# A change to a kernel

A Trainium2 kernel in Tile. Each change is traced through the code before it is run; then its result is given, and at the end why.

## The inputs

From the reference program:

~~~python
D_MODEL = 1024
BATCH = 1
SEQ = 1024
DEPTH = 2
EPS = 1e-6
ROPE_THETA = 10000.0
MASK_VALUE = -1e30
DN_HEADS = 4
DN_DK = 128
DN_DV = 128
DN_CONV = 4
DN_CHUNK = 64
SC_CHANNELS = 512
SC_CONV = 3
HG_HEADS = 4
HG_DK = 128
HG_DV = 128
HG_CHUNK = 64
SWA_PATTERNS = ((128, 1), (512, 4), (2048, 16))
SWA_HEADS = 4
SWA_DH = 128
FFN_HIDDEN = -(-8 * D_MODEL // (3 * 256)) * 256
DN_W = DN_HEADS * DN_DK
DN_VW = DN_HEADS * DN_DV
AB_SPLITS = (2 * DN_W + DN_VW, DN_VW, DN_HEADS, DN_HEADS, SC_CHANNELS, SC_CHANNELS, SC_CHANNELS)
AB_IN = sum(AB_SPLITS)
AB_OUT = DN_VW + SC_CHANNELS
HG_W = HG_HEADS * HG_DK
HG_VW = HG_HEADS * HG_DV
SWA_W = len(SWA_PATTERNS) * SWA_HEADS * SWA_DH
CD_SPLITS = (HG_W, HG_W, HG_VW, HG_VW, SWA_W, SWA_W, SWA_W)
CD_IN = sum(CD_SPLITS)
CD_OUT = HG_VW + SWA_HEADS * SWA_DH
N_EVEN = (DEPTH + 1) // 2
N_ODD = DEPTH // 2
kernel_name = 'hybrid_deltanet_shortconv_hgrn2_dilated_swa'
_drawn_inputs = setup_inputs
def setup_inputs(seed: int = 0) -> dict:
    key = jax.random.key(seed)
    keys = iter(jax.random.split(key, 24))
    f32 = jnp.float32
    def dense(shape, fan_in):
        return jax.random.normal(next(keys), shape, f32) * (fan_in ** -0.5)
    def gain(shape):
        return 1.0 + 0.02 * jax.random.normal(next(keys), shape, f32)
    x = jax.random.normal(next(keys), (BATCH, SEQ, D_MODEL), f32)
    norm_mix_g = gain((DEPTH, D_MODEL))
    norm_ffn_g = gain((DEPTH, D_MODEL))
    norm_final_g = gain((D_MODEL,))
    ab_w_in = dense((N_EVEN, D_MODEL, AB_IN), D_MODEL)
    dn_conv_w = dense((N_EVEN, DN_CONV, 2 * DN_W + DN_VW), DN_CONV)
    dn_a_log = jnp.log(jax.random.uniform(next(keys), (N_EVEN, DN_HEADS), f32, 1.0, 16.0))
    dt = jnp.exp(jax.random.uniform(next(keys), (N_EVEN, DN_HEADS), f32, math.log(1e-3), math.log(1e-1)))
    dn_dt_bias = dt + jnp.log(-jnp.expm1(-dt))
    dn_norm_g = gain((N_EVEN, DN_DV))
    sc_conv_w = dense((N_EVEN, SC_CONV, SC_CHANNELS), SC_CONV)
    ab_w_out = dense((N_EVEN, AB_OUT, D_MODEL), AB_OUT)
    cd_w_in = dense((N_ODD, D_MODEL, CD_IN), D_MODEL)
    hg_lower_bounds = 0.1 * jax.random.normal(next(keys), (N_ODD, HG_W), f32)
    hg_norm_g = gain((N_ODD, HG_DV))
    cd_w_out = dense((N_ODD, CD_OUT, D_MODEL), CD_OUT)
    ffn_w_gate = dense((DEPTH, D_MODEL, FFN_HIDDEN), D_MODEL)
    ffn_w_up = dense((DEPTH, D_MODEL, FFN_HIDDEN), D_MODEL)
    ffn_w_down = dense((DEPTH, FFN_HIDDEN, D_MODEL), FFN_HIDDEN)
    return {'x': x, 'norm_mix_g': norm_mix_g, 'norm_ffn_g': norm_ffn_g, 'norm_final_g': norm_final_g,
            'ab_w_in': ab_w_in, 'dn_conv_w': dn_conv_w, 'dn_a_log': dn_a_log, 'dn_dt_bias': dn_dt_bias,
            'dn_norm_g': dn_norm_g, 'sc_conv_w': sc_conv_w, 'ab_w_out': ab_w_out,
            'cd_w_in': cd_w_in, 'hg_lower_bounds': hg_lower_bounds, 'hg_norm_g': hg_norm_g,
            'cd_w_out': cd_w_out, 'ffn_w_gate': ffn_w_gate, 'ffn_w_up': ffn_w_up, 'ffn_w_down': ffn_w_down}
def setup_inputs(seed=0):
    import zlib
    import numpy as np
    out = dict(_drawn_inputs(seed))
    spreads = {}
    factors = {'norm_ffn_g': 3.262, 'norm_final_g': 2.998, 'dn_norm_g': 7.178, 'hg_norm_g': 8.0}
    for name, (base, spread) in spreads.items():
        noise = np.random.default_rng([zlib.crc32(name.encode()), seed]).standard_normal(out[name].shape)
        drawn = base * np.exp(spread * noise) if base else spread * noise
        out[name] = jnp.asarray(drawn.astype(out[name].dtype))
    for name, factor in factors.items():
        out[name] = (out[name] * factor).astype(out[name].dtype)
    return out
~~~

## The kernel

This version passes the check below. Parts that the changes do not touch are left out, as marked.

~~~python
from contextlib import ExitStack
import numpy as np
import concourse.bass as bass
import concourse.tile as tile
from concourse import mybir
from concourse._compat import with_exitstack
F32 = mybir.dt.float32
F32R = mybir.dt.float32r
I32 = mybir.dt.int32
AF = mybir.ActivationFunctionType
ALU = mybir.AluOpType
PSUM = bass.MemoryType.PSUM
DRAM = bass.MemoryType.DRAM
MULT, ADD, SUB, MAX, MIN = ALU.mult, ALU.add, ALU.subtract, ALU.max, ALU.min
# ... lines 15 to 40 left out
def hybrid_trunk_kernel(ctx: ExitStack, tc: tile.TileContext, x_t, w_all, w_down, w_ba, vecs, c_f, c_i, c_rope, out):
    nc = tc.nc
    V, S, G, T = nc.vector, nc.scalar, nc.gpsimd, nc.tensor
# ... lines 44 to 52 left out
    ring = ctx.enter_context(pool("ring", side="right"))
# ... lines 54 to 67 left out
    onec = const.tile([P, 8], F32, name="onec")
    V.memset(onec, 1.0)
# ... lines 70 to 80 left out
        return ring.tile([P, 2, DM], F32R, tag="w", name="w", bufs=4)
# ... lines 82 to 85 left out
            raw = ring.tile([P, DM], F32, tag="raw", name="raw", bufs=2)
# ... lines 87 to 108 left out
    class Trunk:
# ... lines 110 to 126 left out
        def piece(self, half, d, eng=None, cols=ALL, n=None):
# ... lines 128 to 139 left out
            else:
                (eng or G).tensor_tensor(a, a, q, op=ADD)
        def rms(self, half, cols=ALL, between=lambda: None):
# ... lines 143 to 155 left out
            G.tensor_tensor(r, v, mhalf[:, 0:n], op=ALU.pow)
# ... lines 157 to 188 left out
    class Up:
        early = False
        def __init__(self, layer, left):
# ... lines 192 to 197 left out
            self.x, self.y, self.z, self.u2, self.g1, self.c22 = {}, {}, {}, {}, {}, {}
# ... lines 199 to 202 left out
        def raw(self, kind, f, spare=False):
            t = self.left.tile([P, DM], F32, tag="spare", name="raw", bufs=1) if spare else \
                ring.tile([P, DM], F32, tag="raw", name="raw", bufs=2)
# ... lines 206 to 225 left out
        def sums(self, a, b):
            s = self.left.tile([P, DM], F32, tag="s", name="ws", bufs=1)
            G.tensor_tensor(s[:, HT:], b[:, :HT], b[:, HT:], op=ADD)
            G.tensor_tensor(s[:, :HT], s[:, HT:], a[:, :HT], op=SUB)
            return s
        def sums_late(self, a, b, s):
            G.tensor_tensor(b[:, :HT], a[:, :HT], b[:, :HT], op=SUB)
            G.tensor_tensor(a[:, HT:], a[:, HT:], s[:, :HT], op=SUB)
# ... lines 234 to 251 left out
        def snap(self, f):
            g = self.g1[f] = self.gate()
# ... lines 254 to 257 left out
        def gate11(self, f):
            S.activation(self.g1[f], self.g1[f], AF.Silu)
# ... lines 260 to 276 left out
        def add22(self, f):
            c = self.c22[f] = self.kept(f >= 3, "c22")
# ... lines 279 to 282 left out
        def end21(self, f, t4):
# ... lines 284 to 286 left out
            V.tensor_tensor(h, self.g1.pop(f), x, op=MULT)
            dma(self.hid[0, f], h)
            self.tiles[f] = [h]
        def end12(self, f, b22):
# ... lines 291 to 296 left out
            G.tensor_tensor(h, h, self.c22.pop(f), op=MULT)
# ... lines 298 to 406 left out
                return ring.tile([P, DM], F32, tag="raw", name="raw", bufs=2)
# ... lines 408 to 468 left out
        def turn(self, tr, row, b11, b21, hx, close, left, right):
# ... lines 470 to 477 left out
            u0, g0 = (ring.tile([P, DM], F32, tag="raw", name="raw", bufs=2) for _ in range(2))
# ... lines 479 to 491 left out
            sub(G, u0[:, :HT], g0[:, :HT], u0[:, :HT])
            sub(G, g0[:, HT:], g0[:, HT:], s[:, :HT])
# ... lines 494 to 513 left out
                    if c is lo:
                        between()
            def high(t, src, cs=(lo, hi)):
                for c in cs:
                    S.copy(t[0][:, c, :], src[:, c, :])
            def rest(t, src):
                for c in (lo, hi):
                    sub(V, t[1][:, c, :], src[:, c, :], t[0][:, c, :].bitcast(F32))
            tr.scale(1, row, pb, (0,))
            g = [self.snap(0)]
            low = self.prepared(0, u0, "s3", "a22")
            s = self.left.tile([P, DM], F32, tag="s", name="ws", bufs=1)
            sub(G, s[:, HT:], ga[:, HT:], sa[:, :HT])
            tr.scale(1, row, pb, (1, 2, 3))
            self.upper(a1)
            comb(t1, a0, a1, a0)
            low()
            u1 = self.raw("u", 1)
            tr.scale(1, row, pb, range(KH, KT))
            low = self.prepared(0, g0, None, "s4")
            low()
            u2 = self.raw("u", 2)
            sub(G, u1[:, :HT], ga[:, :HT], u1[:, :HT])
            rest(t1, a0)
            self.p5(0, t1, psm())
            self.p5(1, t1, psm())
            g.append(self.snap(1))
            comb(t2, a0, b1, a0)
            rest(t2, a0)
            self.add11(0, g[0])
            g.append(self.snap(2))
            high(b22, b1)
            V.tensor_tensor(sa[:, HT:], u2[:, :HT], u2[:, HT:], op=ADD)
            sub(V, sa[:, :HT], sa[:, HT:], w2[:, :HT])
            low = self.prepared(2, sa, "s2", "s1")
            sub(G, w2[:, HT:], w2[:, HT:], sa[:, :HT])
            sub(G, u2[:, :HT], w2[:, :HT], u2[:, :HT])
            self.p6(0, t2)
            comb(t3, a1, b1, a1, low)
            self.p6(1, t2)
            rest(t3, a1)
            self.p5(2, t1, psg())
            low = self.prepared(1, u1, "s3", "a22")
            comb(t4, b0, b0, a0, low)
            self.p6(2, t2)
            rest(t4, b0)
            rest(b22, b1)
            close()
            self.right = right("up")
            self.ends((ga, sa, s), u2, w2, g, t3, t4, b22)
            return b22, t3, t4
        def upper(self, b12):
            pass
        def ends(self, one, u2, w2, g, t3, t4, b22):
            s1 = one[2]
            us = [self.take()]
            self.first = [self.hidden()]
            self.p7(0, t3)
            self.add22(0)
            us.append(self.take())
            self.right.tile([P, 32], F32, name="pad")
            self.p7(1, t3)
            self.add22(1)
            self.add11(1, g[1])
            self.gate11(0)
            self.gate11(1)
            low = self.prepared(1, s1, None, "s4", us[0])
            low()
            low = self.prepared(2, u2, "s3", "a22", us[1])
            low()
            self.add11(2, g[2])
            self.part(2, w2, None, "s4")
            a, b = self.raw("g", 3), self.raw("u", 3)
            low = self.prepared(3, a, "a11", "a12")
            self.end(0, t4, b22)
            low()
            s = self.sums(a, b)
            self.w3 = a, b, s
            self.gate11(2)
            self.end(1, t4, b22)
# ... lines 594 to 601 stand in the diff
            self.qk = {f[1:]: dr.tile([2, P, 2, HT], F32, name=f"qk{i}") for i, f in enumerate(self.HEADS) if f[0] == "k"}
            self.bkq = {(h, half): dr.tile([3, P, HT], F32, name=f"bkq{h}{half}") for h in range(4) for half in range(2)}
            self.b12 = dr.tile([P, KH, HT], F32, name="b12")
            self.units = {f: {} for f in range(n)}
            self.x, self.y, self.z, self.u2, self.g1, self.c22 = {}, {}, {}, {}, {}, {}
            self.snaps = self.right = None
        def src(self, kind, f):
            f = self.HEADS[f]
            if f[0] == "k":
                return w_all[W_AT["cd", (16 if kind == "g" else 28) + f[1] * 4 + f[2]]]
            return w_all[W_AT["cd", (4 if kind == "g" else 0) + f[1]]]
        def upper(self, b12):
            dma(self.b12, b12)
        def bounds(self, hp):
            self.lb, self.omlb = hp.tile([P, 4], F32, name="lb"), hp.tile([P, 4], F32, name="omlb")
            es2 = hp.tile([P, 8], F32, name="lbe")
            e, s2 = es2[:, 0:4], es2[:, 4:8]
            raw = vec[:, R_LB:R_LB + 4]
            V.tensor_tensor(e, raw, raw, op=SUB)
            S.activation(e, e, AF.Exp)
            V.reciprocal(s2, e)
            V.tensor_tensor(e, e, s2, op=MULT)
            V.tensor_tensor(self.lb, e, e, op=SUB)
            V.tensor_scalar(self.omlb, self.lb, -1.0, 1.0, op0=MULT, op1=ADD)
        def turned(self):
            return self.right.tile([P, HT], F32, tag="r", name="r", bufs=2)
        def done(self, f, i, half, c, psum=False):
            kind = self.HEADS[f]
            if kind[0] == "k":
                return self.roped(self.qk[kind[1:]][i, :, half], kind[1], half, c, psum)
            if i == 0:
                return self.forget(self.bkq[kind[1], half], kind[1], c)
            return self.query(self.bkq[kind[1], half], c, psum)
        def roped(self, dst, p, half, c, psum):
            t = slice(half * HT, (half + 1) * HT)
            r = self.turned()
            S.copy(r[0:64], c[64:128])
            S.copy(r[64:128], c[0:64])
            G.tensor_tensor(r, r, self.rope[:, 1, t], op=MULT)
            V.tensor_tensor(c, c, self.rope[:, 0, t], op=MULT)
            yield
            if p == 0:
                d = r if psum else c
                V.tensor_tensor(d, c, r, op=ADD)
            else:
                n = (None, 4, 16)[p]
                d = self.scratch("d")
                V.tensor_tensor(d.rearrange("p (r i) -> p i r", r=n), c.rearrange("p (i r) -> p i r", r=n),
                                r.rearrange("p (i r) -> p i r", r=n), op=ADD)
            dma(dst, d)
# ... lines 652 to 660 stand in the diff
            G.tensor_tensor(d, r, c, op=MULT)
            yield
            S.activation(r, c, AF.Ln, scale=self.omlb[:, h:h + 1], bias=self.lb[:, h:h + 1])
            S.activation(d, d, AF.Copy, scale=self.omlb[:, h:h + 1])
            dma(dst[1], d)
            yield
            for j in range(4):
                t = slice(j * P, (j + 1) * P)
                V.tensor_tensor_scan(c[:, t], onec[:, 0:1].to_broadcast([P, P]), r[:, t], 0.0, op0=MULT, op1=ADD)
            dma(dst[0], c)
            yield
        def query(self, dst, c, psum):
            r = self.turned()
            S.activation(r, c, AF.Tanh, scale=0.5)
            yield
            d = r if psum else c
            V.scalar_tensor_tensor(d, r, 1.0, c, op0=ADD, op1=MULT)
            dma(dst[2], d)
            yield
        def add22(self, f):
            c = self.c22[f] = self.kept(f >= 2, "c22")
            S.copy(c, self.x[f])
            V.tensor_tensor(c, c, self.z[f], op=ADD)
        def row2(self, f, t4):
            x = self.x.pop(f)
            self.prod(x, f, "a22", t4, first=False)
            return self.done(f, 1, 0, x, True)
        def row1(self, f, b22):
            z = self.z.pop(f)
            self.prod(z, f, "s4", b22, first=False)
            del self.units[f]
            h = self.u2.pop(f)
            V.tensor_tensor(h, h, z, op=ADD)
            return self.done(f, 0, 1, h)
        def ends(self, one, u2, w2, g, t3, t4, b22):
            us = [self.take()]
            self.rope = self.right.tile([P, 2, T_LEN], F32, name="rope")
            dma(self.rope, c_rope)
            us.append(self.take())
            self.right.tile([P, 32], F32, name="pad")
            self.p7(0, t3)
            self.add22(0)
            self.p7(1, t3)
            self.add22(1)
            self.add11(1, g[1])
            low = self.prepared(1, one[2], None, "s4", us[0])
            low()
            g0 = self.done(0, 0, 0, self.g1.pop(0))
            next(g0)
            low = self.prepared(2, u2, "s3", "a22", us[1])
            low()
            self.add11(2, g[2])
            next(g0)
            self.part(2, w2, None, "s4")
            a, b = self.raw("g", 3), self.raw("u", 3)
            low = self.prepared(3, a, "a11", "a12")
            g1 = self.done(1, 0, 0, self.g1.pop(1))
            next(g1)
            x0 = self.row2(0, t4)
            low()
            next(g1)
            next(x0)
            s = self.sums(a, b)
            self.w3 = a, b, s
            z0 = self.row1(0, b22)
            next(x0)
            next(z0)
            c0 = self.done(0, 1, 1, self.c22.pop(0))
            x1 = self.row2(1, t4)
            next(z0)
            next(c0)
            next(x1)
# ... lines 733 to 739 stand in the diff
                b22, t3, t4 = self.turn(tr, row, b11, b21, hx, close, left, right)
            t1, t2 = self.t12
            n, self.tail = len(self.HEADS), iter(())
            with tc.manual_schedule(engines={E.PE, E.DVE, E.Activation, E.Pool, E.SP}):
                self.p7(2, t3)
                for f in range(3, n):
                    self.pair(f, n, b11, b21, b22, t1, t2, t3, t4)
            return [[b11, b21], [t1, b22]]
        def pair(self, f, count, b11, b21, b22, t1, t2, t3, t4):
            n = f + 1
            more = n < count
            self.p1(f, b11)
            self.add22(f - 1)
            c = self.done(f - 1, 1, 1, self.c22.pop(f - 1))
            if f == 3:
                a, b, s = self.w3
                self.sums_late(a, b, s)
                self.part_b(3, s)
            else:
                self.part_d(f, self.a)
            if more:
                an = self.raw("g", n, n % 3 == 1) if f == 3 else self.next
                if f > 3:
                    bn = self.raw("u", n, n % 3 == 2)
            else:
                low = [self.left.tile([P, DM], F32, tag=t, name="raw", bufs=1) for t in ("spare", "s")]
                for i, raw in enumerate(low):
                    dma(raw.rearrange("p (k t) -> p k t", k=2), self.b12[:, 2 * i:2 * i + 2])
                raws = [ring.tile([P, DM], F32, tag="raw", name="raw", bufs=2) for _ in range(2)]
                for i, raw in enumerate(raws):
                    dma(raw, w_all[W_AT["cd", 8 + i]])
            next(c)
            self.p2(f, b21, psm())
            g = self.snap(f)
            next(self.tail, None)
            if f == 3:
                bn = self.raw("u", n)
                self.part_c(3, b)
                self.part_d(3, a)
            next(c)
            self.add11(f, g)
            next(self.tail, None)
            if more:
                s = self.sums(an, bn)
            g = self.done(f, 0, 0, self.g1.pop(f))
            next(g)
            x = self.row2(f - 1, t4)
# ... lines 787 to 829 stand in the diff
            for raw in raws:
                self.first.append(unit())
                split(self.first[-1][:, 0, :], self.first[-1][:, 1, :], raw)
            next(z)
            next(z, None)
    def down(layer, up, tr, hx, hr, src, step, after):
        NK = NF // 2
        places = iter("hhxxxx" "hhhhxx" "hhxxxx" "hhhhxx" "hhxxxx" "xxhhhh")
        x = [up.bank, psm(), psm(), psm()]
        z = [psg(), psg(), psu(), psu()]
        def weights(src, n):
            w = unit()
            raw = ring.tile([P, DM], F32, tag="raw", name="raw", bufs=2)
            dma(raw[:, 0:n], src)
            split(w[:, 0, 0:n], w[:, 1, 0:n], raw[:, 0:n])
            return w
        def operand(src, i):
            n = min(2, NK - 2 * i)
            p, b = (hx, 6) if next(places) == "x" else (hnp, 8)
            q = p.tile([P, KH, HT], F32R, tag="hn", name="hidq", bufs=b)
            raw = hr.tile([P, 2, HT], F32, tag="hr", name="hr", bufs=2)
            dma(raw[:, 0:n], src[2 * i:2 * i + n].rearrange("f p t -> p f t"))
            split(q[:, 0:n, :], q[:, 2:2 + n, :], raw[:, 0:n])
            return q
        def add(half, d, o, cols=ALL, done=True):
            h = tr.at(half, d)[:, cols]
            with tc.high_priority(offset=100):
                V.tensor_tensor(h, h, o[:, cols], op=ADD)
            if done:
                after(half, d, cols)
        def last(part, d):
            a, b = slice(0, HT // 2), slice(HT // 2, HT)
            with tc.manual_schedule(engines={mybir.EngineType.PE}):
                oa, ob = psu(), psm()
                part(oa, range(NK), a)
                add(1, d, oa, a)
                part(ob, range(3), b)
                r = tr.rms(1, a)
                part(ob, range(3, 7), b)
                scaled(1, a, tr.spread(r))
                part(ob, range(7, NK), b)
                add(1, d, ob, b)
                scaled(1, b, tr.spread(tr.rms(1, b)))
        def s1_done(q):
            if layer == 1 and q == 3:
                add(1, q, z[q], done=False)
        def s3_done(q):
            add(1, q + 4, x[q], done=False)
            add(1, q + 4, z[q])
        wd, sd = w_down[layer], up.sums_d
        b1, b2 = slice(0, NK), slice(NK, NF)
        products = (
            (wd[0, 0], up.hid[0, b1], x, True, lambda q: add(0, q, x[q], done=False)),
            (wd[0, 1], up.hid[0, b2], z, True, lambda q: add(0, q, z[q])),
            (sd[3], up.ts[0], z, True, s1_done),
            (sd[0], up.ts[1], x, False, lambda q: add(1, q, x[q], done=False)),
            (sd[2], up.ts[2], x, False, s3_done),
            (wd[1, 1], up.ts[3], x, False, lambda q: add(0, q + 4, x[q])),
            (sd[1], up.hid[1, b2], z, False, lambda q: add(1, q, z[q])))
        ops = {0: up.lead}
        for n, (w_src, _, banks, new, then) in enumerate(products):
            ops[n + 1] = []
            ws = {} if n else dict(enumerate(up.lead_w))
            def at(t):
                if t // 8 not in ws:
                    m = min(DM, ND - t // 8 * DM)
                    ws[t // 8] = weights(w_src[:, t // 8 * DM:t // 8 * DM + m], m)
                return ws[t // 8], slice(t % 8 * P, (t % 8 + 1) * P)
            for q in range(4):
                def part(o, ks, cols=ALL, first=new):
                    for k in ks:
                        w, c = at(q * NK + k)
                        b = ops[n][k // 2]
                        mm3(o[:, cols], [(w[:, 0, c], w[:, 1, c], b[:, k % 2, cols], b[:, 2 + k % 2, cols])],
                            first and k == 0, k == NK - 1, skip_group_check=True)
                        t = q * NK + k
                        if t % 7 == 3 and t < 42 and n + 1 < len(products):
                            ops[n + 1].append(operand(products[n + 1][1], t // 7))
                if (layer, n, q) == (1, len(products) - 1, 3):
                    last(lambda o, ks, cols: part(o, ks, cols, True), q)
# ... lines 910 to 937 left out
    def mixer_ab(hn, rb, hp, tr, first, second, close):
# ... lines 939 to 952 left out
        def lead(o, half, carry=None):
            xp = fp.tile([P, 3 + HT], F32, tag="xp", name="xp", bufs=3)
            if half == 0:
                G.memset(xp[:, 0:3], 0.0)
            else:
                G.tensor_copy(xp[:, 0:3], carry)
# ... lines 959 to 978 left out
        with ExitStack() as es:
# ... lines 980 to 983 left out
            sc_names = ("beta", "g", "gc", "gl", "c1", "c2", "cu", "gt", "rk", "rq", "bk")
# ... lines 985 to 990 left out
            def scalars():
                with ExitStack() as e2:
# ... lines 993 to 1008 left out
                    V.tensor_scalar(t1, ba[:, :, 0:4], -80.0, None, op0=MAX)
# ... lines 1010 to 1013 left out
                    V.tensor_scalar(t2, t1, 0.0, None, op0=MAX)
# ... lines 1015 to 1029 left out
                    g2 = sca["g"].rearrange("p c h -> p (c h)")
                    T.matmul(o[:, 0:32], tri, g2, start=True, stop=True)
                    T.matmul(o[:, 32:64], ones, g2, start=True, stop=True)
# ... lines 1033 to 1044 left out
                    V.tensor_scalar(sca["c1"], sca["beta"], 0.5, None, op0=MULT)
# ... lines 1046 to 1057 left out
            def short_conv(tick):
# ... lines 1059 to 1063 left out
                for hh in range(2):
                    wb = wload(("abg", 2 * hh), ("abg", 2 * hh + 1))
                    for i in range(2):
# ... lines 1067 to 1069 left out
                        G.memset(cs[:, 0:2], 0.0)
# ... lines 1071 to 1094 left out
            if True:
# ... lines 1096 to 1098 left out
                def conv_silu(h, which, w, half, carry, d):
# ... lines 1100 to 1102 left out
                    if half == 0:
                        G.tensor_copy(carry[:, which, :], xp[:, HT:])
# ... lines 1105 to 1116 left out
                def chunk_mats(h, half, kk, v):
# ... lines 1118 to 1133 left out
                    G.tensor_tensor(r8, n8, mhalf[:, 0:8], op=ALU.pow)
# ... lines 1135 to 1200 left out
            def inverses():
# ... lines 1202 to 1216 left out
                with ExitStack() as e2:
# ... lines 1218 to 1231 left out
                    G.memset(y, 0.0)
                    G.memset(y.rearrange("p a b -> p (a b)")[:, 0:1024:33], 1.0)
# ... lines 1234 to 1246 left out
                    for i in range(2):
                        yts.append(xp_.tile([P, 4, P], F32, name=f"yt{i}"))
                        G.memset(yts[i], 0.0)
                        x64s.append(xp_.tile([64, 4, 64], F32, name=f"x64{i}"))
                        G.memset(x64s[i], 0.0)
# ... lines 1252 to 1255 left out
            def delta(yd, xd, load_al, load_cx):
# ... lines 1257 to 1264 left out
                def level1(c, lv):
# ... lines 1266 to 1271 left out
                    z1 = z1s[c] = bt("z1", [4, 32])
                    for r in (0, 64):
                        V.tensor_copy(z1[r:r + 32], lv[r:r + 32, 0:P].rearrange("p (h t) -> p h t", h=4))
                    for b in range(4):
                        G.tensor_copy(yt[b * 32:(b + 1) * 32, :, b * 32:(b + 1) * 32],
                                      yd[b * 32:(b + 1) * 32, e0:e0 + 4, :])
                    for b in range(2):
                        G.tensor_copy(x64[b * 32:(b + 1) * 32, :, b * 32:(b + 1) * 32],
                                      xd[b * 32:(b + 1) * 32, e0:e0 + 4, :])
                def level2(c, lv):
                    yt, x64, z1 = yts[c % 2], x64s[c % 2], z1s.pop(c)
                    for h in range(4):
                        for r in (0, 64):
                            T.matmul(lv[r:r + 32, 256 + h * 32:256 + (h + 1) * 32], xd[r:r + 32, c * 4 + h, :],
                                     z1[r:r + 32, h, :], start=True, stop=True)
# ... lines 1287 to 1302 left out
                def level4(c, lv):
# ... lines 1304 to 1313 left out
                    V.tensor_tensor(ys[c], yt, hb(sca["c1"][:, c, :]), op=MULT)
# ... lines 1315 to 1362 left out
                def gated(c):
# ... lines 1364 to 1370 left out
                    G.tensor_tensor(rr, ss, mhalf[:, 0:4], op=ALU.pow)
# ... lines 1372 to 1422 left out
    def mixer_cd(hn, hp, pairs):
# ... lines 1424 to 1428 left out
        with ExitStack() as es:
# ... lines 1430 to 1447 left out
            G.memset(attn, 0.0)
# ... lines 1449 to 1463 left out
            def hgrn(h, half, states):
                b, kk, q = raws.pop(2 * h + half)
                def decayed(bs):
# ... lines 1467 to 1478 left out
                    else:
                        S.activation(mb[:, :, 1, :], mb[:, :, 1, :], AF.Exp)
                        G.tensor_copy(mb[:, :, 0, :], kb[:, :, 0, :])
# ... lines 1482 to 1521 left out
                for r in range(4):
                    z = slice(r * 32, (r + 1) * 32)
                    G.tensor_copy(attn[z, :, z], ac[z])
# ... lines 1525 to 1581 left out
                G.tensor_tensor(rr, ss, mhalf[:, 0:4], op=ALU.pow)
# ... lines 1583 to 1646 left out
            class Attend:
# ... lines 1648 to 1674 left out
                def scores(self, n):
# ... lines 1676 to 1681 left out
                    for j, jj, m, z in self.blocks(n):
# ... lines 1683 to 1685 left out
                        S.activation(s[:, z], s[:, z], AF.Exp, scale=-1.0, bias=nm, accum_out=self.st[:, j, 1:2])
                def short_scores(self, n):
# ... lines 1688 to 1696 left out
                    for x in range(2):
# ... lines 1698 to 1700 left out
                        S.activation(s[:, z], s[:, z], AF.Exp, scale=-1.0, bias=nm,
# ... lines 1702 to 1845 left out
            for i in range(2):
                diag.append(tl(f"dp{i}", (256,)))
                G.memset(diag[i], 0.0)
# ... lines 1849 to 1872 left out
        S.activation(hi, x, AF.Copy, scale=g)
        V.scalar_tensor_tensor(lo, x, g, hi.bitcast(F32), op0=MULT, op1=SUB)
# ... lines 1875 to 1885 left out
        u, raw = unit(), ring.tile([P, DM], F32, tag="raw", name="raw", bufs=2)
# ... lines 1887 to 1908 left out
    ring.tile([P, 24], F32, name="pad")
# ... lines 1910 to 1928 left out
        S.activation(h, h, AF.Copy, scale=vec[:, R_FIN + d:R_FIN + d + 1])
# ... lines 1930 to 2055 left out
~~~

## The check

Each version is built for the chip and then run in the instruction-level simulator with its race detector on. The run must end, and the outputs must be finite and agree with the reference within bounds. A version can fail by a data race, a semaphore race, a deadlock, NaN or inf, wrong values, a read of memory that it has not written, or a refusal by the build. The simulator fills memory that was never written with NaN and refuses most reads of bytes that still belong to an earlier tile. Tile gives a tile its slot at its first write; tiles of one tag take their slots in the order in which the code first writes them, while other ready work may be reordered; a deadlock over slots is found when the kernel is built.

## Change 1, to the kernel above

~~~diff
--- before.py
+++ after.py
@@ -594,8 +594,8 @@
             self.block_load()
     class Pairs(Up):
         early = True
-        HEADS = (("k", 0, 0), ("k", 0, 1), ("k", 0, 2), ("k", 0, 3), ("f", 0), ("k", 1, 0), ("k", 1, 1), ("f", 1),
-                 ("k", 1, 2), ("k", 1, 3), ("f", 2), ("k", 2, 0), ("k", 2, 1), ("f", 3), ("k", 2, 2), ("k", 2, 3))
+        HEADS = (("k", 0, 0), ("k", 0, 1), ("k", 0, 2), ("k", 0, 3), ("k", 1, 0), ("k", 1, 1), ("f", 0), ("k", 1, 2),
+                 ("k", 1, 3), ("f", 1), ("k", 2, 0), ("k", 2, 1), ("f", 2), ("k", 2, 2), ("f", 3), ("k", 2, 3))
         def __init__(self, left):
             self.left, self.n = left, 0
             n = len(self.HEADS)
@@ -652,9 +652,9 @@
             yield
         def forget(self, dst, h, c):
             r = self.turned()
-            G.tensor_scalar(c, c, -44.0, None, op0=MAX)
+            V.tensor_scalar(c, c, -44.0, None, op0=MAX)
             S.activation(r, c, AF.Exp, scale=-1.0)
-            G.tensor_scalar(c, r, 1.0, None, op0=ADD)
+            S.activation(c, r, AF.Identity, bias=onec[:, 0:1])
             yield
             V.reciprocal(c, c)
             d = self.scratch("d")
@@ -733,7 +733,7 @@
             z1 = self.row1(1, b22)
             next(c0)
             next(x1)
-            self.spill = (z1, self.done(1, 1, 1, self.c22.pop(1)), self.done(2, 0, 0, self.g1.pop(2)))
+            self.spill = (self.done(1, 1, 1, self.c22.pop(1)), z1, self.done(2, 0, 0, self.g1.pop(2)))
         def run(self, tr, row, b11, b21, hx, close, left, right):
             E = mybir.EngineType
             with tc.manual_schedule(engines={E.PE, E.DVE, E.Activation, E.Pool}):
@@ -787,43 +787,45 @@
             next(x)
             if more:
                 self.part_a(n, an)
+            next(g)
             z = self.row1(f - 1, b22)
             next(x)
-            next(g)
             if more:
                 self.sums_late(an, bn, s)
             self.p6(f, t2)
             next(z)
+            next(g, None)
             self.p5(f, t1, psg())
             if more:
                 self.part_b(n, s)
-                if f == 3:
-                    z1, c1, g2 = self.spill
-                    for x in (z1, z, c1, z1, g2, c1):
-                        next(x)
-                    z = g2
-                next(g, None)
                 if n + 1 < count:
                     self.next = self.raw("g", n + 1, (n + 1) % 3 == 1)
+                next(z)
                 self.part_c(n, bn)
-                next(z)
                 next(g, None)
+                if f in (3, 4, 5):
+                    x = self.spill[f - 3]
+                    next(x)
+                    next(x)
                 self.tail = z
                 self.a = an
                 self.p7(f, t3)
                 return
             next(z)
+            next(g, None)
             for i, raw in enumerate(low):
                 raw = raw.rearrange("p (k t) -> p k t", k=2)
                 split(t1[0][:, 2 * i:2 * i + 2], t1[1][:, 2 * i:2 * i + 2], raw)
             self.p7(f, t3)
             self.add22(f)
-            c = self.done(f, 1, 1, self.c22.pop(f))
+            c, y = self.done(f, 1, 1, self.c22.pop(f)), z
             next(c)
             x = self.row2(f, t4)
+            next(y, None)
             next(x)
             next(c)
             z = self.row1(f, b22)
+            next(y, None)
             next(x)
             next(z)
             self.first = []
~~~

### Trace

1. The diff, hunk by hunk.
 - `HEADS`: the four `("f", h)` entries move from indices 4, 7, 10, 13 to 6, 9, 12, 14. The last two heads become 14 = `("f", 3)` and 15 = `("k", 2, 3)`.
 - `forget`: the clamp moves from Pool to DVE, and the add of 1 moves from Pool to an `Identity` activation with `onec[:, 0:1]`. Tiles touched: `c`, and `r` (tag `r`).
 - `ends`: the `spill` tuple is reordered to (c22 of head 1, `z1`, g1 of head 2).
 - `pair`: the steps of the generators `g`, `z`, `x` are re-interleaved, and spill is spread over f = 3, 4, 5. In the last pair the old `z` continues as `y`, beside `c` and `x`. Tags touched: `r` (bufs=2), the scratch `d`, and the holders of g1, u2 and c22.

2. Generator lengths.
 - `roped` has two steps: the first ends at the `yield` after `V.tensor_tensor(c, c, self.rope[:, 0, t], op=MULT)`, the second after `dma(dst, d)`.
 - `query` has two.
 - `forget` has four: clamp/exp/add; reciprocal and `d`; `Ln` into `r` with `dma(dst[1], d)`; then the scan reading `r[:, t]` with `dma(dst[0], c)`.
 - So a `forget` holds its `r` from step 1 through step 4. A `roped` or `query` holds its `r` from step 1 through step 2.

3. Does the head reorder break an index? `src` and `done` both read `self.HEADS[f]`. `qk` is keyed on `f[1:]` of the k heads and `bkq` on `(h, half)`. The set of heads is unchanged, so every DRAM destination is still written once under its own name.

4. Are the new operands legal? `V.tensor_scalar(c, c, -44.0, None, op0=MAX)` may touch SBUF or PSUM. `S.activation(c, r, AF.Identity, bias=onec[:, 0:1])` takes a per-partition bias, and `V.memset(onec, 1.0)` wrote it. It computes r + 1, the same value as before.

5. Does any `next` without a default run off the end? In an ordinary pair, `g` gets `next(g)`, `next(g)`, `next(g, None)`, `next(g, None)`: four steps for `forget`, two plus harmless defaults for `roped`. `z` gets two plain steps and then two `next(self.tail, None)` in the next pair. `x` and `c` get two each. Each spill entry belongs to head 1 or 2, both k heads, so two steps are right. No StopIteration arises.

6. Longer lives from spill: g1 of head 2 now lasts to the end of pair 5, and u2 of head 1 to the end of pair 4. The bodies of `gate`, `kept` and `p6` are left out, so their buffer counts are unknown. Nothing is concluded there.

7. Slots of tag `r`: `self.right.tile([P, HT], F32, tag="r", name="r", bufs=2)`. How many are live, taking the worst ordinary pair?
 - f = 6, head 6 `("f", 0)`: `g` step 1 takes one, `x` step 1 a second, `g` step 2 keeps its own, `x` step 2 frees, `z` step 1 takes the second, `g` step 3, `z` step 2 frees (head 5 is roped), `g` step 4 frees. Maximum 2.
 - f = 7: `z` is the `forget` of head 6. `g` (roped) and `x` (query) are both done before `z` step 1. After step 2, `z` becomes the tail holding one.
 - f = 8: `c` step 1 takes the second, tail step 3, `c` step 2 frees, tail step 4 frees. Only after that does `g` start. Maximum 2.
 - f = 3 to 5 with spill: `z` there is roped and finished before the spill entry takes its single tile. Maximum 1 at that point.

8. The last pair, f = 15, with head 14 a `forget` and `more` false.
 - `g` (roped) and `x` of head 14 finish both steps before `z = self.row1(14)` takes `r`. Call that tile rA, written by the `Exp`.
 - `z` gets `next(z)` after `p6` and `next(z)` after `p5`, so it stands at step 2. rA is still needed by steps 3 and 4.
 - `c, y = self.done(f, 1, 1, self.c22.pop(f)), z` and `next(c)`: `c` is roped and takes rB. Both slots are now held.
 - `x = self.row2(f, t4)`, then `next(y, None)`: step 3 of `forget`, which writes `Ln` into rA. rA stays held for the scan.
 - `next(x)`: head 15 is roped, so `S.copy(r[0:64], c[64:128])` is the first write of a third tile, rC.
 - Only afterwards come `next(c)` (last read of rB, by the DVE add) and, later, `next(y, None)` (last read of rA, by the DVE scan).

9. Must rC's wait be fatal, or can DVE free a slot while ScalarE waits? The calls sit inside `tc.manual_schedule(engines={E.PE, E.DVE, E.Activation, E.Pool, E.SP})`, so each of these engines keeps code order.
 - ScalarE: x's `S.copy` into rC waits for rA or rB to be released.
 - DVE, in order: x's `V.tensor_tensor(c, c, self.rope[:, 0, t], op=MULT)`, then c's step-2 add into scratch reading rB, then y's scans reading rA.
 - That DVE multiply overwrites x's `c` in place, and x's `S.copy` calls read the same `c` before it. The write must wait for those reads.
 - Hence copy → release of rB or rA → DVE add or scan → DVE multiply ahead of them in the queue → copy. The cycle closes. The Trainium skill's PSUM page gives VectorE and ScalarE strict FIFO queues, so nothing on the chip steps past the stuck multiply either.

10. Does the version before the change meet the same count? Its head 14 was `("k", 2, 2)`, so `z` was roped and gave up its `r` after two steps, before `c` and `x` started. The third live tile comes from moving `("f", 3)` to 14 together with the deferred `y` steps.

11. Weighing. The value changes in `forget`, the DRAM names and the generator counts hold. The g1 and u2 lifetimes cannot be settled from the printed lines. The `r` cycle in the last pair rests on printed lines only: two slots, three live tiles, and an in-place multiply ordered ahead of both releases. It is met when the build assigns slots, ahead of any numerical result. The forecast is a deadlock found at the build.

Verdict before the run: it deadlocks (chance of passing: 5 in 100).

### Result

The version deadlocked.

~~~text
DeadlockException: Deadlock detected!
Tile raw_12246 (needed by I-12247, InstDMACopy from kernel.py::87) is waiting for a slot of tag 'raw' (without tag= or offset=, a tile's tag is its name) of pool 'ring' (bufs=2); all of that tag's slots are held by raw_11653, raw_11654.
Tile r_11787 (needed by I-11788, InstTensorCopy from kernel.py::638) is waiting for a slot of tag 'r' (without tag= or offset=, a tile's tag is its name) of pool 'up' (bufs=2); all of that tag's slots are held by r_11728, r_11767.
Tile q_12374 (needed by I-12377, InstDMACopy from kernel.py::1458) is waiting for a slot of tag 'q' (without tag= or offset=, a tile's tag is its name) of pool 'mix' (bufs=2); all of that tag's slots are held by q_11988, q_11994.
Tile m_12500 (needed by I-12501, InstTensorTensor from kernel.py::1476) is waiting for a slot of tag 'm' (without tag= or offset=, a tile's tag is its name) of pool 'mix' (bufs=3); all of that tag's slots are held by m_12378, m_12383, m_12494.
Tile b_12718 (needed by I-12721, InstDMACopy from kernel.py::1458) is waiting for a slot of tag 'b' (without tag= or offset=, a tile's tag is its name) of pool 'mix' (bufs=2); all of that tag's slots are held by b_11992, b_12372.
Tile kk_12719 (needed by I-12722, InstDMACopy from kernel.py::1458) is waiting for a slot of tag 'kk' (without tag= or offset=, a tile's tag is its name) of pool 'mix' (bufs=2); all of that tag's slots are held by kk_11993, kk_12373.
Tile t_12995 (needed by I-12996, InstActivation from kernel.py::1530) is waiting for a slot of tag 't' (without tag= or offset=, a tile's tag is its name) of pool 'mix' (bufs=1); all of that tag's slots are held by t_12591.
If the tiles on a line above must be live at the same time, raise bufs= for their tag or give some of them another tag.
  line 2053, in kernel: with _tile.TileContext(nc) as tc:
~~~

## Trying a fix

Steps 8 and 9 found it: r_11787 at line 638 is the first copy of head 15's `x`, while r_11728 (`y`) and r_11767 (`c`) fill bufs=2. A repair must issue the second `next(c)` before `next(x)`, which leaves the deferred `y` steps alone.

~~~diff
--- before.py
+++ after.py
@@ -823,6 +823,6 @@
             x = self.row2(f, t4)
             next(y, None)
+            next(c)
             next(x)
-            next(c)
             z = self.row1(f, b22)
             next(y, None)
~~~

The DVE add that last reads the `r` tile of `c` now precedes the multiply of `x`, so the copy can take that slot. Then `y` ends and `x` ends before `z` starts: at most two tiles of tag `r`. The scratch `d` of `y` is sent out in its third step, ahead of that of `c`. No tile is added. What remains is a second fault in left-out holders or later tags, which looks unlikely because the build had already placed the earlier pairs. Chance of passing: 88 in 100.

The patched version passed the check.

The run confirms that the patched version is built, ordered and numerically right; it was not run on a chip. The patch cures the fault and gives up only the start of `x` ahead of the second step of `c`. "A repair must issue the second `next(c)` before `next(x)`" is too strong: running the last step of `y` before `next(x)` would also free a slot. The pairing of two tile numbers with `y` and `c` is inferred from their order. No other printed place needs mending.

## Why change 1 failed

A new tile of a tag with all slots held can be written only after a release. That release must not sit, on an engine kept in code order, behind an operation that waits, directly or through others, for the new tile to be written; here the multiply waits for the copy into it. The rule comes from the code's `bufs=2`, from Tile giving a slot at the first write, and from the message. Before the change head 14 was `("k", 2, 2)`, so `z` had given up its `r` before `c` and `x` began.

On a chip. The build stops while the instructions are being ordered, so no program exists and nothing reaches a chip.

The trace in hindsight. Steps 7 to 9 decided it. Step 8's order (forget's `r`, then c's, then x's) agrees with the ascending numbers in the message, and step 9 names the in-place multiply that closes the cycle.

Step 9 infers from `manual_schedule` that engines keep code order; the result fits that reading. Step 6 left the lives of g1 and u2 open on left-out lines. The patched version keeps the same spill order and passes, so that doubt is settled for this check.

To carry over. When a reorder changes which generators overlap, recount the live tiles of each tag in every trip that it touches, the last one included. Where they exceed the slots, check whether the operation that would free a slot sits, on an engine kept in code order, behind one that waits, directly or through others, for the new tile.
